# A change to a kernel

A Trainium2 kernel in raw Bass. Each change is traced through the code before it is run; then its result is given, and at the end why.

## The inputs

From the reference program:

~~~python
D_MODEL = 1024
BATCH = 1
SEQ = 512
DEPTH = 2
GRID_W = 64
CTX_LEN = 256
N_MIXERS = 2
N_GLA_LAYERS = (DEPTH + 1) // 2
N_MLA_LAYERS = DEPTH // 2
EPS = 1e-6
GLA_HEADS = 4
GLA_DK = D_MODEL // 2 // GLA_HEADS
GLA_DV = D_MODEL // GLA_HEADS
GLA_GATE_RANK = 16
GLA_GATE_NORMALIZER = 16.0
GLA_CHUNK = 64
GLA_IN = 2 * GLA_HEADS * GLA_DK + 2 * GLA_HEADS * GLA_DV
MLA_HEADS = 8
MLA_NOPE = 128
MLA_ROPE = 64
MLA_QK = MLA_NOPE + MLA_ROPE
MLA_V = 128
MLA_Q_RANK = 384
MLA_KV_RANK = 256
MLA_DOWN = MLA_Q_RANK + MLA_KV_RANK + MLA_ROPE
ROPE_THETA = 10000.0
ROPE_FREQS = MLA_ROPE // 4
Q_BLOCK = 128
D_FF = 2816
CONV_W = 3
HEAD_DIM = 64
SWA_Q_HEADS = 8
SWA_KV_HEADS = 2
WINDOW = 128
BLOCK = 128
DIFF_HEADS = 4
DIFF_QK_DIM = 64
DIFF_V_DIM = 2 * DIFF_QK_DIM
D_FF_2 = ((8 * D_MODEL // 3 + 127) // 128) * 128
CONV_WIDTH = 3
NEG = -1e30
SWA_Q = SWA_Q_HEADS * HEAD_DIM
SWA_KV = SWA_KV_HEADS * HEAD_DIM
DIFF_Q = DIFF_HEADS * 2 * DIFF_QK_DIM
DIFF_V = DIFF_HEADS * DIFF_V_DIM
def setup_inputs(seed=0):
    out = dict(first_inputs(seed))
    for name, value in second_inputs(seed + 1).items():
        if name != "x":
            out[name + "_2"] = value
    return out
def setup_inputs(seed=0):
    import zlib
    import numpy as np
    out = dict(_drawn_inputs(seed))
    spreads = {}
    factors = {'gla_gate_b': 4.126,
     'gla_out_norm': 4.358,
     'mla_q_lora_norm': 8.0,
     'mla_kv_lora_norm': 3.168,
     'mla_q_norm': 8.0,
     'mla_k_norm': 8.0,
     'ffn_conv_b': 3.029,
     'qn_a_2': 8.0,
     'kn_a_2': 8.0,
     'sink_2': 8.0,
     'qn_b_2': 5.516,
     'kn_b_2': 5.922,
     'lk2_2': 4.175,
     'subln_2': 3.916,
     'g_ffn_2': 3.25,
     'conv_b_2': 4.673}
    for name, (base, spread) in spreads.items():
        noise = np.random.default_rng([zlib.crc32(name.encode()), seed]).standard_normal(out[name].shape)
        drawn = base * np.exp(spread * noise) if base else spread * noise
        out[name] = __import__('jax').numpy.asarray(drawn.astype(out[name].dtype))
    for name, factor in factors.items():
        out[name] = (out[name] * factor).astype(out[name].dtype)
    return out
~~~

## The kernel

This version passes the check below. Parts that the changes do not touch are left out, as marked.

~~~python
from contextlib import ExitStack
import numpy as np
import concourse.bass as bass
from concourse import mybir
F32 = mybir.dt.float32
F32R = mybir.dt.float32r
I32 = mybir.dt.int32
ALU = mybir.AluOpType
ACT = mybir.ActivationFunctionType
AX = mybir.AxisListType
P = 128
D = 1024
DT = D // P
NX, NC_ = 512, 256
NT = NX + NC_
SEG_X, SEG_C = (0, NX), (NX, NT)
ALL, ONLY_X = (SEG_X, SEG_C), (SEG_X,)
WIDE = NT + 2
SHIFTED, SHIFTED_X = ((0, WIDE),), ((0, NX + 2),)
# ... lines 20 to 27 left out
NTT = NT // P
LIFT = 20
SLOT = FH * P
ARENA = 32768
RING = 3 * SLOT
# ... lines 33 to 40 stand in the diff
C_ID, C_ONE, C_BLK, C_LAM, C_SEL, C_FIX = 0, 128, 256, 384, 390, 392
PC_COS, PC_SIN, PC_MASK = 128, 640, 1152
# ... lines 43 to 77 left out
    return np.concatenate([fix, gla, axial, plain], axis=1).astype(np.float32)
def wait(eng, point):
    if point is not None:
        eng.wait_ge(*point)
class Counts:
    def __init__(self, sems):
        self.sems, self.n, self.passed = sems, {k: 0 for k in sems}, []
    def at(self, name, lag=0, on=None):
        v = self.n[name] - lag
        return (self.sems[on or name], v) if v > 0 else None
    def next(self, name, by=1):
        self.n[name] += by
        return self.at(name)
    def out(self, name, by=1):
        self.n[name] += by
        self.passed = [*self.passed[-1:], self.at(name)]
        return self.sems[name], by
    def before_last(self):
        return self.passed[0] if len(self.passed) == 2 else None
def columns(w, c, n=P):
    return w[:, c:c + n]
# ... lines 99 to 109 left out
def ffn_tiles(up, down):
    out = []
    for half in range(2):
        for i in range(FH):
            out += [(8, P, lambda g, c=part * FF + (half * FH + i) * P: columns(up(g), c)) for part in range(2)]
        out += [(FH, P, lambda g, r=half * FH * P, c=m * P: columns(down(g)[r:r + FH * P], c)) for m in range(8)]
# ... lines 116 to 129 stand in the diff
        t += [(8, P, lambda g, l=l, c=j * 64: paired(two(g["w_in_2"][l], c, c + 256), 32)) for j in range(4)]
        t += [(8, P, lambda g, l=l, m=m: second_columns(g["w_in_2"][l], m)) for m in range(4, 18)]
        for part in range(2):
# ... lines 133 to 138 stand in the diff
        return ADA_FIRST + b
    return 48 + n // 3 if n % 3 == 0 else 64 + n - n // 3 - 1
def paired_rows(w):
    return np.concatenate([w[a + 64 * j:a + 64 * j + 64] for j in range(4) for a in (0, 256)] + [w[512:]], axis=0)
# ... lines 143 to 176 left out
    return np.concatenate([v, v], axis=1)
# ... lines 178 to 183 left out
    return np.concatenate([v, np.zeros_like(v)], axis=1)
# ... lines 185 to 196 left out
def mla_specs(QN0, QR0, MK0, MV0):
    s = [dict(kind="norm", latent="q", k=3, dmas=2, segs=ONLY_X, half=True, dim=64, gain="qn_rope",
              dst=QR0 + j * NX, rope=QR0 + j * NX) for j in range(4)]
    s += [dict(kind="norm", latent="q", k=3, dmas=1, segs=ONLY_X, half=False, dim=P, gain="qn_nope",
# ... lines 201 to 207 stand in the diff
        return dict(kind="norm", k=8, dmas=dmas, segs=ONLY_X, half=True, dim=64, gain=gain, dst=dst, rope=dst)
    def turned(dst, pitch):
        return dict(kind="turn", k=8, dmas=1, segs=ONLY_X, dst=dst, pitch=pitch)
# ... lines 211 to 216 left out
def build(nc, A, out):
    ctx = ExitStack()
    with ctx:
# ... lines 220 to 226 left out
        WL = sb("w_lo", [P, RING], F32R)
        WH = sb("w_hi", [P, RING], F32R)
        X = sb("X", [P, DT, NT])
        T = sb("temps", [P, 6, NT])
        SQSUM = sb("square_sum", [P, NT])
        CF = sb("fixed_constants", [P, C_FIX])
# ... lines 233 to 251 left out
        START = [0]
# ... lines 253 to 264 left out
        PS = ctx.enter_context(nc.psum_tensor("psum", [P, 8, 512], F32))
# ... lines 266 to 271 left out
        def flat(q):
            return PSF[:, q * 1024:q * 1024 + NT]
# ... lines 274 to 281 left out
        def lin_at(t, segs, slots, upper=0):
            if segs in (SHIFTED, SHIFTED_X) and slots == 4:
                return raw_tile(ALL if segs is SHIFTED else ONLY_X, t - FFN_T[segs is SHIFTED_X])
            if segs is SHIFTED or segs is SHIFTED_X:
                a = t % slots * 1024 + (128 if segs is SHIFTED else 256)
                return PSF[:, a:a + segs[0][1]]
# ... lines 288 to 295 stand in the diff
            return WH[:, PLACE[t]:PLACE[t] + ROWS[t] * P]
        def w_lo(t):
            return WL[:, PLACE[t]:PLACE[t] + ROWS[t] * P]
        def f_(start, size):
            return AF[:, start:start + size]
        def r_(start, size):
            return AR[:, start:start + size]
# ... lines 303 to 318 left out
        V0, W0, QK0, R0, W2_0, Z1_0 = 18432, 0, 12288, 24576, 30720, 31744
# ... lines 320 to 352 left out
        CN0, LC0, QN0, QR0, MK0, MV0, KPE0, PT0 = 3072, 18560, 12288, 10240, 16384, 22528, 28672, 29440
# ... lines 354 to 358 left out
        SCALED = [ADA_IN[:, 0:NX], ADA_IN[:, NX:2 * NX]]
        QA0, KA0, VA0, QB0, KB0, VB0, PT2, E2 = 8192, 10240, 10752, 11264, 13312, 15360, 17408, 19456
        names = """setup_dma x_in0 x_in1 x_in2 x_in3 x_in4 x_in5 x_in6 x_in7 pc_dma w_in0 w_in1 w_in2 w_in3 w_in4 w_in5 ada_in0 ada_in1 ada_in2 ada_in3 ada_in4 ada_in5 ada_in6 ada_in7 rows_in rows_silu block_in0 block_in1 block_in2 block_in3 late_in0 late_in1 out_dma w2_dma
            vt_in ready act_own dve_own w_hi w_lo lin_done free_a free_v
# ... lines 363 to 369 stand in the diff
        def conv_col(kind, l, tap, part, half, i):
            if kind == 1:
# ... lines 372 to 388 left out
        def decay(h, kind):
# ... lines 390 to 395 stand in the diff
            return QK0 + (h + 4 * v) * NT
        def ffn_sum(t):
            return pair((t + (2 if t == FFN_T[0] else 0)) % 4)
# ... lines 399 to 408 left out
        LATENTS = ((3, NX, LC0, 384, CNQ0), (2, NT, LC0 + 3 * NX, 256, CN0), (1, NT, LC0 + 3 * NX + 2 * NT, 64, None))
        E1 = [T[:, 2 + n, :] for n in range(4)]
        KV_ROOT, KPE_ROOT, KPE_SQ = (f_(a, NT) for a in (6144, 9216, 8448))
        KV_BUFS = [X[:, 3 * t:3 * t + 3, NX:NT] for t in range(2)]
        def thirds(ap):
# ... lines 414 to 425 stand in the diff
        PTB = AF[:, PT2:PT2 + 2048].rearrange("p (t q) -> p t q", q=NX)
# ... lines 427 to 435 left out
        def _(sp):
            C = Counts(sems)
            def load(t):
                if FREED[t] > 0:
                    sp.wait_ge(sems["lin_done"], FREED[t])
                src = weights[START[t]:START[t + 1]].rearrange("(p n) -> p n", p=P)
                sp.dma_start(raw(t), src).then_inc(*C.out(f"w_in{t % N_IN}", 16))
# ... lines 443 to 460 left out
            sp.dma_start(f_(C_ROWS[0], 2048), A["c_rows"]).then_inc(*C.out("rows_in", 16))
# ... lines 462 to 466 left out
            for t in range(4, N_TILES):
# ... lines 468 to 471 left out
                if t == FFN_T[0] + 3:
                    sp.dma_start(f_(C_ROWS[1], 2048), A["c_rows"]).then_inc(*C.out("rows_in", 16))
# ... lines 474 to 476 left out
                if t == FFN_T[1]:
                    sp.wait_ge(sems["rope_made"], MLA_ROPES)
# ... lines 479 to 485 left out
        def _(pool):
            C = Counts(sems)
            pool.dma_start(CF[:, :], const[:, 0:C_FIX]).then_inc(*C.out("setup_dma", 16))
            def swap_rows(to, dst, landed):
                for row in range(2):
                    pool.dma_start(to[row:P:2, :], AF[1 - row:P:2, dst:dst + NX]).then_inc(*C.out(landed, 16))
            def swap(dst, made, turned):
                pool.wait_ge(sems["tail_made"], made)
                if turned >= 2:
                    pool.wait_ge(sems["rope_made"], turned)
                swap_rows(ROTATED[turned % 2], dst, f"rot_in{turned % 2}")
            pool.wait_ge(sems["lin_done"], FFN_T[0] + 2)
# ... lines 498 to 501 left out
            pool.wait_ge(sems["kpe_made"], 1)
            swap_rows(KPE_TURNED, KPE0, "kpe_in")
            specs = mla_specs(QN0, QR0, MK0, MV0)
            for n in range(4):
                swap(specs[n]["rope"], n + 1, n)
            specs = second_specs(QA0, KA0, VA0, QB0, KB0, VB0)
# ... lines 508 to 514 left out
        def _(pe):
            C = Counts(sems)
            ident, ones, blk = CF[:, C_ID:C_ID + P], CF[:, C_ONE:C_ONE + P], CF[:, C_BLK:C_BLK + P]
            mm = pe.matmul
            def linear(n, segs, hi, lo, free, slots, ready=None, between=None, upper=0, inside=None, freed=None):
                tiles = range(C.n["lin_done"], C.n["lin_done"] + n)
                for t in tiles:
                    if inside is None:
                        pe.wait_ge(sems["w_lo"], t + 1)
                    wait(pe, C.at(free, lag=slots - 1) if freed is None else freed or None)
                    C.n[free] += 1
                n_k = ROWS[tiles[0]]
                for k in range(n_k):
# ... lines 528 to 530 left out
                    for t in tiles:
                        if inside is not None and k == 0:
                            pe.wait_ge(sems["w_lo"], t + 1)
# ... lines 534 to 537 left out
                        if k == n_k - 1:
                            last.then_inc(*C.out("lin_done"))
# ... lines 540 to 547 left out
            def norm_sum(segs, at=None):
                dst = at if at is not None else ffn_sum(C.n["lin_done"]) if segs is ALL else PS[:, 4, :]
# ... lines 550 to 573 left out
            hi, lo = hi_of(NT), lo_of(NT)
# ... lines 575 to 588 left out
            def ahead_of(k, t):
                if k + 2 < FIRST and t == 0:
                    modulation(k + 2)
# ... lines 592 to 604 stand in the diff
                    return mm(work(d)[:, a:a + n], AF[64 * d:64 * d + 32, W2_0 + h * P:W2_0 + (h + 1) * P],
                              AF[64 * d:64 * d + 32, Z1_0 + a:Z1_0 + a + n], start=True, stop=True)
                part(0, 512, 256).then_inc(*C.out("z_shared"))
                part(0, 0, 512).then_inc(*C.out("z_done"))
                part(1, 256, 512)
# ... lines 610 to 620 stand in the diff
            Vt = AF[:, V0:V0 + 6 * D].rearrange("p (t v) -> p t v", v=D)
            def turn_keys(h):
# ... lines 623 to 629 left out
            def turn_out(h, free):
                pe.wait_ge(*free)
                pe.wait_ge(*C.next("on_made", NTT))
# ... lines 633 to 636 left out
            def gla_scores(h):
                wait(pe, C.at("o_taken"))
                C.n["o_taken"] += 2
                q, k, ks = lambda d: queries(h, d), lambda d: keys(h, d), lambda d: gla_tile(h, 6 + d)
                def at(d, t):
                    return PS[:, d, t * P:(t + 1) * P] if t < 4 else PS[:, 2, d * 256 + (t - 4) * P:d * 256 + (t - 3) * P]
# ... lines 643 to 709 left out
            def ffn(segs, raw=False):
                nt = width(segs)
                hi, lo = (raw_hi, raw_lo) if raw else (wide_of(0), wide_of(1)) if segs is ALL else (hi_of(nt), lo_of(nt))
                a_hi = lambda k, a, n: r_(act_row(k, nt) + a, n)
                a_lo = lambda k, a, n: r_(act_row(FH + k, nt) + a, n)
                upper = 4 if segs is ONLY_X and not raw else 0
                if raw:
                    linear(1, segs, hi, lo, "free_v", 4, progress("raw_done", 8), between=lambda k: norm_sum(segs) if k == 6 else None)
                else:
# ... lines 719 to 725 left out
                    for n, count in enumerate((0, 1, 2, 3) if segs is ALL else (0, 0, 3, 3)):
                        freed = (sems["up_taken"], base + count) if count else ()
# ... lines 728 to 733 left out
            class Tail:
                def __init__(self):
                    self.n = 0
                def stage2(self, spec, behind):
                    par = self.n % 2
                    self.n += 1
                    pe.wait_ge(*C.at("free_a", lag=behind))
                    wait(pe, C.at("tail_sum", lag=1, on="tail_made"))
                    dst = flat(2 + par)
                    if spec["kind"] == "norm":
                        if spec["segs"] is ALL:
                            dst = pair(2 + par)
                        for s, n in pieces(spec["segs"]):
                            last = mm(dst[:, s:s + n], blk if spec["half"] else ones, T[:, par, s:s + n], start=True, stop=True)
                    else:
# ... lines 749 to 759 stand in the diff
            pe.wait_ge(*C.at("free_v", lag=1))
            linear(1, SHIFTED_X, wide_hi, wide_lo, "down_taken", 2, progress("raw_done", 8),
                   between=lambda k: norm_sum(ALL, pair(2)) if k == 6 else None)
            def latent_sum(m):
                if m == 2:
                    pe.wait_ge(*C.next("kpe_squared"))
                    pe.wait_ge(sems["rs_made"], ROOTS_AHEAD + 1)
                else:
                    pe.wait_ge(*C.next("lat_sum"))
                segs = ONLY_X if m == 0 else ALL
                dst = PS[:, 4, :] if m == 0 else pair(2)
                src = KPE_SQ if m == 2 else SQSUM
# ... lines 772 to 780 left out
            specs = mla_specs(QN0, QR0, MK0, MV0)
            def lin(n, s):
                if n == 0:
                    pe.wait_ge(*C.next("cn_done", 3))
                if n == 12:
                    pe.wait_ge(*C.next("cn_done", 2))
                if s["latent"] == "q":
                    h2, l2 = (lambda k, a, m: r_(CNQ0 + k * NX + a, m)), (lambda k, a, m: r_(CNQ0 + 1536 + k * NX + a, m))
                else:
                    h2, l2 = (lambda k, a, m: r_(CN0 + k * NT + a, m)), (lambda k, a, m: r_(CN0 + 1536 + k * NT + a, m))
                linear(1, s["segs"], h2, l2, "free_a", 2)
                if n == 0:
# ... lines 793 to 802 stand in the diff
                return 2 * (n // 8) + n % 2, n // 2 % 4
            def plain(n):
# ... lines 805 to 817 left out
            def turn(n):
# ... lines 819 to 824 left out
            def values(n):
# ... lines 826 to 829 left out
                for t in range(6):
                    last = mm(PS[:, 2 + h % 2, q * P:(q + 1) * P], VM[:, t, h * P:(h + 1) * P], PT1[n % 4][:, t * P:(t + 1) * P],
# ... lines 832 to 842 stand in the diff
                        values(s - 4)
                    if s + 2 < 32:
# ... lines 845 to 851 left out
            specs = second_specs(QA0, KA0, VA0, QB0, KB0, VB0)
# ... lines 853 to 855 left out
            for l in range(2):
                def sums():
                    norm_sum(ONLY_X)
                    pe.wait_ge(*C.next("lam_in"))
                    mm(PS[:, 5, 0:2], ones, ST[:, 32:34], start=True, stop=True).then_inc(*C.out("lam_sum"))
# ... lines 861 to 863 left out
                def taken_from(n):
                    if specs[n]["kind"] == "norm":
                        pe.wait_ge(sems["tail_rs"], normed + sum(s["kind"] == "norm" for s in specs[:n + 1]))
                    else:
                        pe.wait_ge(sems["tail_made"], tails + n + 1)
                def tail(n):
                    pe.wait_ge(sems["free_a"], first + n + 1)
# ... lines 871 to 877 left out
                    last.then_inc(*C.out("tail_sum"))
                def scores(n):
# ... lines 880 to 883 left out
                    if n == 0:
                        pe.wait_ge(sems["rope_made"], turns + 5)
                        pe.wait_ge(sems["tail_made"], tails + 6)
# ... lines 887 to 893 left out
                def turn(n):
# ... lines 895 to 924 left out
                        pe.wait_ge(sems["rope_made"], turns + 10 + j)
# ... lines 926 to 938 left out
                    def at(k):
                        if n == 0 and k == 3:
                            sums()
                        if p is not None:
                            if k == 0:
                                scores(p)
                            if k == 2:
                                turn(p - 1)
                            if k == 4:
                                values(p - 2)
                                scores(p + 1)
                        if n == 17 and k == 3:
                            wide_scores(0)
                        if n and k == (3 if p is None else 5):
                            tail(n - 1)
                        if n == 17 and k == 6:
                            wide_scores(1)
                        if p is not None:
                            if k == 6:
                                turn(p)
                            if k == 7:
                                values(p - 1)
# ... lines 961 to 967 left out
                def turn(n):
# ... lines 969 to 1023 left out
        def _(act):
            C = Counts(sems)
            eps = CF[:, C_LAM + 5:C_LAM + 6]
            def step(out_, in_, func, signal, after=None, **kw):
                wait(act, after or C.before_last())
                act.activation(out_, in_, func, **kw).then_inc(*C.out(signal))
# ... lines 1030 to 1039 left out
            def ahead():
                t = C.n["lin_done"]
                C.n["lin_done"] += 1
                split_to(t + 2)
                if C.n["w_hi"] == t + 3 and t + 3 < N_TILES and FREED[t + 3] < t:
                    split_to(t + 3)
                return t
# ... lines 1047 to 1111 left out
            def ffn_up(kind, l, half, segs):
                nt = width(segs)
                for i in range(FH):
                    raw = kind == 2
                    for part in range(2):
# ... lines 1117 to 1121 left out
                        if kind == 1 or part == 0:
                            src = SCALED[i % 2] if raw else up_at(t, segs)
                            if raw:
                                act.wait_ge(*C.next("raw_scaled"))
                            elif half == 0 and 2 * i + part < FIRST_RAW:
                                src = raw_taken_to(segs, 2 * i + part)
                                act.wait_ge(*C.next("up_taken"))
                                if i == part == 0:
                                    act.wait_ge(sems["h_done"], (3 if segs is ALL else 4) * DT)
# ... lines 1131 to 1134 left out
                            else:
                                act.wait_ge(*C.at("lin_done"))
# ... lines 1137 to 1191 left out
            def silu_rows(n):
                act.wait_ge(*C.next("rows_in", 16))
                step(f_(C_ROWS[n], 2048), f_(C_ROWS[n], 2048), ACT.Silu, "rows_silu")
# ... lines 1195 to 1200 stand in the diff
                    act.wait_ge(sems["mod_made"], FIRST + MIX_BLOCKS)
                if m == 0:
# ... lines 1203 to 1212 stand in the diff
                    load_set(LN_EXP_SET)
                    softplus(0)
# ... lines 1215 to 1280 left out
            def pipeline(specs, slots, latents):
                for n in range(len(specs) + 1):
                    latents(n)
                    if n < len(specs):
                        par, sp_ = n % 2, specs[n]
                        t = ahead()
                        act.wait_ge(*C.at("lin_done"))
                        wait(act, C.at("tail_sum", on="tail_made"))
                        src, nt = lin_at(t, sp_["segs"], slots), width(sp_["segs"])
                        if sp_["kind"] == "norm":
                            step(T[:, par, 0:nt], src, ACT.Square, "act_own")
                            step(T[:, 2 + par, 0:nt], src, ACT.Copy, "free_a")
                        else:
                            step(T[:, par, 0:nt], src, ACT.Copy, "free_a")
                    if n >= 1:
                        par, sp_ = (n - 1) % 2, specs[n - 1]
                        C.n["tail_sum"] += 1
                        if sp_["kind"] == "norm":
                            act.wait_ge(*C.at("tail_sum"))
                            nt = width(sp_["segs"])
                            src = pair(2 + par) if sp_["segs"] is ALL else PS[:, 4 + 2 * par, :]
                            inverse_root(T[:, 4 + par, 0:nt], src, sp_["dim"], "tail_rs")
# ... lines 1303 to 1305 left out
            def squares(m):
                n_t, nt, base, _, _ = LATENTS[m]
                wait(act, C.at("free_a"))
# ... lines 1309 to 1313 left out
            def latent_high(m):
                n_t, nt, _, _, dst = LATENTS[m]
                for t in range(n_t):
# ... lines 1317 to 1319 left out
                    else:
                        step(r_(dst + t * nt, nt), T[:, 3 if t % 2 == 0 else 5, 0:nt], ACT.Copy, "h_hi")
            def latents(n):
                if n == 0:
                    latent_root(1)
                if n == 1:
# ... lines 1326 to 1331 stand in the diff
                segs = ONLY_X if m < 3 else ALL
                for s in segs:
                    part = down_latent(m)[:, s[0]:s[1]]
                    step(part, part, ACT.Identity, "free_a" if s is segs[-1] else "act_own",
# ... lines 1336 to 1346 left out
            def exps(n):
                b = n % 2
                act.wait_ge(*C.next("nm_made"))
                step(E1[n % 4], flat(2 + b), ACT.Exp, "e_made", scale=SC,
                     bias=ST[:, 16 * b + 1:16 * b + 2], accum_out=ST[:, 16 * b + 2:16 * b + 3])
            def turned(n):
                act.wait_ge(*C.next("tp_done"))
                step(PT1[n % 4], flat(0), ACT.Copy, "pt_made")
# ... lines 1355 to 1363 stand in the diff
                    if p > 4 and p % 4 == 1:
                        outputs(2 * (p // 4 - 1) + s % 2)
            residual(ONLY_X, True, UP_ROWS[ONLY_X])
            ffn(1, 1, ONLY_X, mod_shift(1, 1), gain=later_rows(lambda m: v_("g_attn", m)))
            specs = second_specs(QA0, KA0, VA0, QB0, KB0, VB0)
            SC = 0.125
            for l in range(2):
# ... lines 1371 to 1375 left out
                def squared(n):
                    act.wait_ge(*C.next("raw_scaled"))
                    if n >= 2:
                        act.wait_ge(sems["tail_sum"], summed + n - 1)
                    step(T[:, n % 2, 0:NX], T[:, 2 + n % 2, 0:NX], ACT.Square if specs[n]["kind"] == "norm" else ACT.Copy, "free_a")
                def tail_root(n):
                    if specs[n]["kind"] != "norm":
                        return
                    act.wait_ge(sems["tail_sum"], summed + n + 1)
                    if n >= 2:
                        act.wait_ge(sems["tail_made"], tails + n - 1)
                    inverse_root(T[:, 4 + n % 2, 0:NX], PS[:, 0, :], 64, "tail_rs")
                def exps(n):
                    if n >= 16:
                        return
                    q, w = n % 4, window(n % 4)[1] * P
                    act.wait_ge(*C.next("nm_made"))
                    for hf in range(2):
                        e = f_(E2 + q * 1024 + hf * w, w)
                        step(e, e, ACT.Exp, "act_own", scale=SC, bias=ST[:, 16 * q + 4 + hf:16 * q + 5 + hf],
                             accum_out=ST[:, 16 * q + 8 + hf:16 * q + 9 + hf])
                    step(ST[:, 16 * q + 10:16 * q + 12], ST[:, 16 * q + 6:16 * q + 8], ACT.Exp, "e_made")
# ... lines 1398 to 1470 left out
        def _(dve):
            C = Counts(sems)
            def step(op, signal, *args, after=None, **kw):
                wait(dve, after or C.before_last())
                op(*args, **kw).then_inc(*C.out(signal))
            tt, stt, ts, cp = dve.tensor_tensor, dve.scalar_tensor_tensor, dve.tensor_scalar, dve.tensor_copy
# ... lines 1477 to 1479 left out
                    dve.wait_ge(sems["w_hi"], t + 1)
                    step(tt, "w_lo", w_lo(t), raw(t), w_hi(t).bitcast(F32), ALU.subtract)
            def ahead():
                t = C.n["lin_done"]
                C.n["lin_done"] += 1
                split_to(t + 2)
                return t
            def up_norm(segs, gain, shift):
# ... lines 1488 to 1495 left out
                def taken(j):
                    src = raw_tile(segs, j)
                    dve.wait_ge(sems["lin_done"], t + j + 1)
# ... lines 1499 to 1501 left out
                for k in range(DT):
# ... lines 1503 to 1505 left out
                    for s in segs:
                        hi, lo = [wide_of(n)(k, s[0], seg_n(s)) if segs is ALL else (hi_of, lo_of)[n](NX)(k, s[0], seg_n(s)) for n in range(2)]
# ... lines 1508 to 1580 left out
            def ffn_up(kind, l, half, segs):
                nt = width(segs)
                for i in range(FH):
                    raw = kind == 2
                    for part in range(2):
# ... lines 1586 to 1590 left out
                        src = raw_taken_to(segs, 2 * i + part) if first_raw else up_at(t, segs)
                        if raw and part == 0:
                            dve.wait_ge(*C.at("lin_done"))
                            src = SCALED[i % 2]
# ... lines 1595 to 1630 left out
            def one_gain(k):
# ... lines 1632 to 1637 left out
                wait(dve, C.at("dve_own"))
            def gains(l, kd):
                wait(dve, C.at("mod_made"))
# ... lines 1641 to 1673 left out
            for k in range(FIRST):
# ... lines 1675 to 1681 left out
                if k + 1 < FIRST:
                    rows(k + 1)
# ... lines 1684 to 1690 stand in the diff
                    src = gla_tile(h, d) if h else key_gates(h, d)
                    step(stt, "z_taken", key_gates(h, d), work(d), 0.0, src, ALU.min, ALU.subtract)
# ... lines 1693 to 1727 left out
            for t in range(24):
                if 2 <= t <= MIX_BLOCKS // 2 + 1:
# ... lines 1730 to 1739 stand in the diff
                if t in (21, 22):
                    running_sum(0, t - 21)
# ... lines 1742 to 1790 left out
            dve.wait_ge(sems["lin_done"], 25)
# ... lines 1792 to 1823 left out
            def rotate(dst, key=False):
                r = (C.n["rope_made"] - 1) % 2
                dve.wait_ge(*C.next("kpe_in" if key else f"rot_in{r}", 32))
# ... lines 1827 to 1829 left out
            def pipeline(specs, latents):
                for n in range(len(specs) + 1):
                    latents(n)
                    if n < len(specs):
                        ahead()
                    if 1 <= n <= len(specs):
                        par, s_ = (n - 1) % 2, specs[n - 1]
                        C.n["tail_sum"] += 1
                        nt = width(s_["segs"])
                        if s_["kind"] == "norm":
                            dve.wait_ge(*C.next("tail_rs"))
                            step(stt, "tail_made", f_(s_["dst"], nt), T[:, 2 + par, 0:nt], v_(s_["gain"]), T[:, 4 + par, 0:nt],
                                 ALU.mult, ALU.mult)
                        else:
                            dve.wait_ge(*C.at("tail_sum"))
                            rows = AF[:, s_["dst"]:s_["dst"] + nt // P * s_["pitch"]].rearrange("p (t v) -> p t v", v=s_["pitch"])[:, :, 0:P]
                            step(cp, "tail_made", rows, flat(2 + par)[:, 0:nt].rearrange("p (t v) -> p t v", v=P))
                    if n >= ROPE_LAG and specs[n - ROPE_LAG].get("rope") is not None:
                        rotate(specs[n - ROPE_LAG]["rope"])
            dve.wait_ge(*C.next("rs_made"))
            def taken(m):
                t = C.n["lin_done"] - 1
                src = lin_at(t, SHIFTED_X if m < 3 else SHIFTED, 2)
                dve.wait_ge(*C.at("lin_done"))
# ... lines 1854 to 1858 left out
            def latent_sum(m):
                nt, n_t = NX if m == 0 else NT, 3 - m
                dve.wait_ge(*C.next("lat_sq", n_t))
# ... lines 1862 to 1864 left out
            def latent(m):
                n_t, nt, base, _, dst = LATENTS[m]
# ... lines 1867 to 1873 left out
            def latents(n):
                _, nt, base, _, dst = LATENTS[1]
# ... lines 1876 to 1882 left out
                if n == 2:
                    for t in range(2):
                        dve.wait_ge(*C.next("h_hi"))
                        a = dst + t * nt
                        step(tt, "cn_done", thirds(r_(a + 1536, nt)), KV_BUFS[t], thirds(r_(a, nt).bitcast(F32)), ALU.subtract)
# ... lines 1888 to 1893 stand in the diff
                if m == 2:
                    latent_sum(0)
                if m == 3:
                    latent(0)
# ... lines 1898 to 1901 left out
            def negated_max(n):
                b = n % 2
                if b == 0:
                    dve.wait_ge(*C.next("sc_done"))
                step(dve.reduce_max, "dve_own", ST[:, 16 * b:16 * b + 1], flat(2 + b), AX.X)
                step(ts, "nm_made", ST[:, 16 * b + 1:16 * b + 2], ST[:, 16 * b:16 * b + 1], -SC, None, ALU.mult, after=C.at("dve_own"))
            def probs(n):
                b = n % 2
                dve.wait_ge(*C.next("e_made"))
                step(dve.reciprocal, "dve_own", ST[:, 16 * b + 3:16 * b + 4], ST[:, 16 * b + 2:16 * b + 3])
                step(ts, "p_made", E1[n % 4], E1[n % 4], ST[:, 16 * b + 3:16 * b + 4], None, ALU.mult, after=C.at("dve_own"))
            def low(h):
# ... lines 1914 to 1920 stand in the diff
                    negated_max(2 * p + 1)
# ... lines 1922 to 1930 left out
            specs = second_specs(QA0, KA0, VA0, QB0, KB0, VB0)
            one = lambda m, s: G1S[:, 0:1]
            dve.wait_ge(*C.next("pc_dma", 16))
            for l in range(2):
# ... lines 1935 to 1959 left out
                def probs(n):
                    e, s, w, _ = stats(n)
                    dve.wait_ge(*C.next("e_made"))
                    step(tt, "dve_own", ST[:, s + 12:s + 14], ST[:, s + 8:s + 10], ST[:, s + 10:s + 12], ALU.add)
                    step(dve.reciprocal, "dve_own", ST[:, s + 12:s + 14], ST[:, s + 12:s + 14], after=C.at("dve_own"))
                    step(tt, "p_made", e, e, ST[:, s + 12:s + 14].rearrange("p (h o) -> p h o", o=1).broadcast_to([P, 2, w]), ALU.mult,
                         after=C.at("dve_own"))
# ... lines 1967 to 1970 left out
                def scaled(n):
                    dve.wait_ge(sems["lin_done"], t0 + n + 1)
                    step(tt, "raw_scaled", halves(T[:, 2 + n % 2, 0:NX]), halves(lin_at(t0 + n, ONLY_X, 2, t0)), RS, ALU.mult,
                         after=C.at("tail_made") if n >= 2 else None)
                def tail(n):
                    s_ = specs[n]
                    if s_["kind"] == "norm":
                        dve.wait_ge(*C.next("tail_rs"))
                        step(stt, "tail_made", f_(s_["dst"], NX), T[:, 2 + n % 2, 0:NX], v_(s_["gain"], l), T[:, 4 + n % 2, 0:NX],
                             ALU.mult, ALU.mult)
                    else:
                        dve.wait_ge(sems["tail_sum"], tails + n + 1)
# ... lines 1983 to 2073 left out
~~~

## The check

Each version is built for the chip and then run in the instruction-level simulator with its race detector on. The run must end, and the outputs must be finite and agree with the reference within bounds. A version can fail by a data race, a semaphore race, a deadlock, NaN or inf, wrong values, a read of memory that it has not written, or a refusal by the build. The simulator fills memory that was never written with NaN and refuses most reads of bytes that still belong to an earlier tile. The race detector takes semaphore waits and drains, with what follows from them, as order. Queue order serves between TensorE's matmuls and transposes, except in the row-tile case below; on another engine it does not order a compute instruction's write after an earlier compute instruction's read, whatever the distance. It also counts as data races, when nothing orders them, two engines on one PSUM bank and 32-partition quadrant, reads included; two matmuls from different row tiles of one tiling mode into one bank and quadrant; and two Pool instructions in which different Q7 cores both read or both write the same 16 partitions, the cores being counted from each operand's start partition. A wait on an engine's compute instruction covers its earlier compute instructions. Most reads of SBUF or PSUM bytes last written under another tensor's name are refused, padding included.

## Change 1, to the kernel above

~~~diff
--- before.py
+++ after.py
@@ -33,8 +33,9 @@
 N_IN = 6
 GLA_OUT = 25
 ADA_FIRST, ADA_STEPS, FIRST = 16, 96, 8
-FFN_T = (33, 135)
-PACKED = ((0, 25), (93, 136), (195, 229), (289, 323))
+FFN_T = (33, 129)
+PACKED = ((0, 25), (93, 130), (189, 223), (283, 317))
+V_T = FFN_T[1] - 10
 LN_EXP_SET = 6
 SILU_SET = 18
 LAMBDA_INIT = [0.8 - 0.6 * float(np.exp(-0.3 * l)) for l in range(2)]
@@ -116,14 +117,17 @@
     return out
 def weight_tiles():
     t = [(8, P, lambda g: apart(g["gla_gate_w1"][0, 0], g["gla_gate_w1"][0, 1]))]
-    t += [(8, P, lambda g, c=m * P: columns(g["gla_w_in"][0], c)) for m in range(24)]
+    t += [(8, P, lambda g, c=m * P: columns(g["gla_w_in"][0], c)) for m in range(8)]
+    t += [(8, P, lambda g, r=c * 2 * P, v=D + u * NX: columns(g["gla_w_in"][0][r:r + 2 * P], v, NX)) for u in range(2) for c in range(4)]
+    t += [(8, P, lambda g, c=m * P: columns(g["gla_w_in"][0], c)) for m in range(16, 24)]
     t += [(8, P, lambda g, c=m * P: columns(g["gla_w_out"][0], c)) for m in range(8)]
     t += ffn_tiles(lambda g: g["ffn_w_up"][0], lambda g: g["ffn_w_down"][0])
     t += [(8, P, lambda g, c=m * P: columns(g["mla_w_down"][0], c)) for m in range(5)]
     t += [(8, P, lambda g: paired(two(g["mla_w_down"][0], 640, 640), 16))]
     t += [(3, P, lambda g, c=j * 384 + 128: paired(two(g["mla_w_uq"][0], c, c + 192), 16)) for j in range(4)]
     t += [(3, P, lambda g, c=h * 192: columns(g["mla_w_uq"][0], c)) for h in range(8)]
-    t += [(2, P, lambda g, c=h * 256 + o: columns(g["mla_w_ukv"][0], c)) for o in (0, 128) for h in range(8)]
+    t += [(2, P, lambda g, c=h * 256: columns(g["mla_w_ukv"][0], c)) for h in range(8)]
+    t += [(8, P, lambda g, u=u: value_columns(g["mla_w_ukv"][0], u)) for u in range(2)]
     t += [(8, P, lambda g, c=m * P: columns(g["mla_w_out"][0], c)) for m in range(8)]
     t += ffn_tiles(lambda g: g["ffn_w_up"][1], lambda g: g["ffn_w_down"][1])
     for l in range(2):
@@ -133,6 +137,8 @@
             t += [(4, P, lambda g, l=l, r=part * 512, c=m * P: columns(paired_rows(g["w_out_2"][l])[r:r + 512], c)) for m in range(8)]
         t += ffn_tiles(lambda g, l=l: g["w_up_2"][l], lambda g, l=l: g["w_down_2"][l])
     return t
+def value_columns(w, u):
+    return np.concatenate([columns(w, h * 256 + 128) for h in range(4 * u, 4 * u + 4)], axis=1)
 def vector_rows(b):
     n = b - 32
     if n < 0:
@@ -201,7 +207,6 @@
                dst=QN0 + h * NX) for h in range(8)]
     s += [dict(kind="norm", latent="kv", k=2, dmas=1, segs=ALL, half=False, dim=P, gain="kn_nope",
                dst=MK0 + h * NT) for h in range(8)]
-    s += [dict(kind="turn", latent="kv", k=2, dmas=1, segs=ALL, dst=MV0 + h * P, pitch=D) for h in range(8)]
     return s
 def second_specs(QA0, KA0, VA0, QB0, KB0, VB0):
     def normed(dst, gain, dmas=1):
@@ -288,8 +293,8 @@
             if segs is ALL:
                 return pair((t + upper + (2 if FFN_T[0] <= t < FFN_T[0] + 60 else 0)) % slots)
             if slots == 4:
-                return PS[:, upper + t % 4, :]
-            return PS[:, (upper + 2 * (t - upper)) % 4, :] if upper else PS[:, 2 * (t % 2), :]
+                return PS[:, upper + (t - FFN_T[1] + 3) % 4, :]
+            return PS[:, (2 * t - upper - FFN_T[1] + 3) % 4, :] if upper else PS[:, 2 * (t % 2), :]
         def raw(t):
             return RAW[:, PLACE[t]:PLACE[t] + ROWS[t] * P]
         def w_hi(t):
@@ -363,7 +368,7 @@
             tr_done cs_made ada_done ada_turned rows_made mod_made res_sq sq_added sum_done rs_made t_made h_hi h_done
             vt_done z_shared z_done z_taken l_made b_made exps_made ends_made ks_made lk_made qk_made q2_made kt_done kt_made sc_done mt_made
             state_done upd o_done o_taken sq_made on_made ot_done ot_taken gated u_made silu_made prod_made act_hi act_ready
-            tail_sum tail_rs tail_made rot_in0 rot_in1 kpe_in rope_made down_taken up_taken lat_sq lat_sum kpe_squared cn_done kpe_made
+            tail_sum tail_rs tail_made rot_in0 rot_in1 kpe_in rope_made down_taken v_done v_even v_odd up_taken lat_sq lat_sum kpe_squared cn_done kpe_made
             nm_made e_made p_made tp_done pt_made pv_done y_hi y_done od_made
             lam_in lam_sum lam_exp sub_rs zero_made raw_hi raw_done raw_scaled dve_gate""".split()
         sems = {n: ctx.enter_context(nc.semaphore(n)) for n in names}
@@ -390,6 +395,8 @@
             return DEC[:, h % 2, kind * 2 * NCH:(kind + 1) * 2 * NCH].rearrange("p (d c) -> p d c", d=2)
         def tile_decay(h):
             return DEC[:, h % 2, 6 * NCH:7 * NCH].rearrange("p (d t) -> p d t", d=2)
+        def gla_value_bank(u, r):
+            return PS[:, ((4, 5, 6, 7, 2, 3), (0, 1, 4, 5, 6, 7))[u][r], :]
         def r_tile(h, v):
             return R0 + (2 * h + v) * NT
         def y_tile(h, v):
@@ -414,12 +421,18 @@
             return ap.rearrange("p (a b) -> p a b", a=3)
         ROOTS_AHEAD = 4
         DOWN_RS = X[:, 0:3, NX:NT]
+        def value_bank(i):
+            return PS[:, (2, 3, 0, 1)[i % 4], :]
+        def value_ready(i):
+            return (sems["lin_done"], V_T + 1 + i // 6) if i % 6 == 5 else (sems["v_done"], i + int(i < 5))
+        def value_rows(i):
+            return f_(MV0 + i % 6 * D + i // 6 * NX, NX)
         def down_latent(m):
             return f_(LC0 + (m * NX if m < 3 else 3 * NX + (m - 3) * NT), NX if m < 3 else NT)
         def down_shift(m):
             return ST[:, 48 + 2 * m:50 + 2 * m]
         MLA_ROPES, ROPES, ROPE_LAG = 5, 13, 4
-        MLA_TAILS = 28
+        MLA_TAILS = 20
         KPE_TURNED = f_(8448, NX)
         ROTATED = [ADA_IN[:, 0:NX], ADA_IN[:, NX:2 * NX]]
         PT1 = [AF[:, PT0 + i * NT:PT0 + (i + 1) * NT] for i in range(4)]
@@ -592,13 +605,28 @@
                 if k + 2 < FIRST and t == 2:
                     turn_modulation(k + 2)
             linear(3, ALL, hi, lo, "free_a", 4, progress("h_done", 8), inside=ahead_of)
-            def turn_v(s, behind):
-                pe.wait_ge(*C.at("free_a", lag=behind))
-                wait(pe, C.at("vt_done"))
-                C.n["vt_done"] += 1
-                for t in range(6):
-                    last = pe.transpose(flat(2)[:, t * P:(t + 1) * P], T[:, s, t * P:(t + 1) * P], ident)
-                last.then_inc(*C.out("tr_done"))
+            def values_tile(u, c):
+                t = C.n["lin_done"]
+                pe.wait_ge(sems["w_lo"], t + 1)
+                for r in range(NTT):
+                    if c == 0:
+                        if u == 0 and r == 4:
+                            pe.wait_ge(*C.at("free_a", lag=1))
+                        if u == 1 and r == 0:
+                            pe.wait_ge(*C.at("free_a"))
+                        if u == 1 and r >= 2:
+                            pe.wait_ge(sems["vt_done"], r - 1)
+                    rows = slice(r * P, (r + 1) * P)
+                    for k in range(2):
+                        w = slice(k * NX, (k + 1) * NX)
+                        h, l = hi(2 * c + k)[:, rows], lo(2 * c + k)[:, rows]
+                        mm(gla_value_bank(u, r), h, w_hi(t)[:, w], start=(c == 0 and k == 0), stop=False)
+                        mm(gla_value_bank(u, r), l, w_hi(t)[:, w], start=False, stop=False)
+                        last = mm(gla_value_bank(u, r), h, w_lo(t)[:, w], start=False, stop=(c == 3 and k == 1))
+                    if r == NTT - 1:
+                        last.then_inc(*C.out("lin_done"))
+                    elif c == 3:
+                        last.then_inc(*C.out("tr_done"))
             def decays(h):
                 wait(pe, C.at("kt_made"))
                 def part(d, a, n):
@@ -610,11 +638,14 @@
                 pe.wait_ge(*C.at("z_shared"))
                 part(1, 0, 256).then_inc(*C.out("z_done"))
             for m in range(2, 24):
+                if 8 <= m <= 15:
+                    values_tile((m - 8) // 4, (m - 8) % 4)
+                    continue
+                if m in (16, 17):
+                    pe.wait_ge(sems["vt_done"], 6 if m == 16 else 8)
                 linear(1, ALL, hi, lo, "free_a", 2)
-                if 9 <= m <= 16:
-                    turn_v((m - 1) % 2, 1)
                 if m == 18:
-                    pe.wait_ge(*C.at("vt_done"))
+                    pe.wait_ge(*C.next("vt_done", 2 * NTT))
                     pe.wait_ge(*C.next("w2_dma", 16))
                     decays(0)
             pe.wait_ge(*C.at("free_a"))
@@ -749,11 +780,13 @@
                         for t in range(width(spec["segs"]) // P):
                             last = pe.transpose(dst[:, t * P:(t + 1) * P], T[:, par, t * P:(t + 1) * P], ident)
                     last.then_inc(*C.out("tail_sum"))
-            def pipeline(specs, lin):
+            def pipeline(specs, lin, beside):
                 tail = Tail()
                 for n in range(len(specs) + 1):
                     if n < len(specs):
                         lin(n, specs[n])
+                    else:
+                        beside()
                     if n >= 1:
                         tail.stage2(specs[n - 1], int(n < len(specs)))
             wide_hi, wide_lo = raw_of(DOWN_ROWS, 0), raw_of(DOWN_ROWS, 1)
@@ -793,10 +826,26 @@
                     latent_sum(2)
                 if n == 1:
                     pe.wait_ge(sems["rs_made"], ROOTS_AHEAD + 2)
-            pipeline(specs, lin)
-            pe.wait_ge(*C.at("tail_sum", on="tail_made"))
-            pe.wait_ge(sems["rope_made"], MLA_ROPES)
-            pe.wait_ge(*C.at("free_a"))
+            def value_row(i):
+                t = C.n["lin_done"]
+                if i % 6 == 0:
+                    pe.wait_ge(sems["w_lo"], t + 1)
+                if i < 4:
+                    pe.wait_ge(*C.at("free_a", lag=int(i < 2)))
+                else:
+                    pe.wait_ge(sems["v_odd" if i % 2 else "v_even"], i // 2 - 1)
+                a = CN0 + i % 6 * P
+                for k in range(2):
+                    w = slice(k * NX, (k + 1) * NX)
+                    rows_hi, rows_lo = r_(a + k * NT, P), r_(a + 1536 + k * NT, P)
+                    mm(value_bank(i), rows_hi, w_hi(t)[:, w], start=(k == 0), stop=False)
+                    mm(value_bank(i), rows_lo, w_hi(t)[:, w], start=False, stop=False)
+                    last = mm(value_bank(i), rows_hi, w_lo(t)[:, w], start=False, stop=(k == 1))
+                last.then_inc(*C.out("lin_done" if i % 6 == 5 else "v_done"))
+            def first_values():
+                value_row(0)
+                value_row(1)
+            pipeline(specs, lin, first_values)
             VM = AF[:, MV0:MV0 + 6 * D].rearrange("p (t v) -> p t v", v=D)
             first = C.n["nm_made"]
             def block_of(n):
@@ -832,11 +881,20 @@
                               start=(t == 0), stop=(t == 5))
                 if q == 3:
                     last.then_inc(*C.out("pv_done"))
+            for i in range(2, 6):
+                value_row(i)
+            pe.wait_ge(*C.at("tail_sum", on="tail_made"))
+            pe.wait_ge(sems["rope_made"], MLA_ROPES)
             plain(0)
             plain(1)
             rotated(0)
+            for i in range(6, 12):
+                value_row(i)
             for p in range(18):
                 for s in (2 * p, 2 * p + 1):
+                    if s == 2:
+                        pe.wait_ge(*C.next("v_even", 6))
+                        pe.wait_ge(*C.next("v_odd", 6))
                     if 2 <= s < 34:
                         turn(s - 2)
                     if s >= 4:
@@ -1195,6 +1253,11 @@
             silu_rows(0)
             for m in range(25):
                 t = ahead()
+                if 9 <= m <= 16:
+                    for r in range(NTT if m in (12, 16) else 0):
+                        act.wait_ge(*(C.next("tr_done") if r < NTT - 1 else C.at("lin_done")))
+                        step(f_(V0 + r * D + (m - 9) // 4 * NX, NX), gla_value_bank((m - 9) // 4, r), ACT.Copy, "vt_done")
+                    continue
                 act.wait_ge(*C.at("lin_done"))
                 src = lin_at(t, ALL, 4 if m < 3 else 2)
                 if m == 17:
@@ -1203,10 +1266,6 @@
                     step(f_(Z1_0, NT), src, ACT.Identity, "free_a", bias=v_("gate_one"))
                 elif m <= 8:
                     step(f_(QK0 + (m - 1) * NT, NT), src, ACT.Copy, "free_a")
-                elif m <= 16:
-                    if m >= 11:
-                        act.wait_ge(*C.next("tr_done"))
-                    step(T[:, (m - 1) % 2, :], src, ACT.Copy, "free_a")
                 else:
                     step(f_(R0 + (m - 17) * NT, NT), src, ACT.Silu, "free_a")
                 if m == 19:
@@ -1326,6 +1385,12 @@
                     latent_root(2)
                 if n == 2:
                     latent_high(1)
+                if n == 20:
+                    ahead()
+                    value_row(0)
+            def value_row(i):
+                act.wait_ge(*value_ready(i))
+                step(value_rows(i), value_bank(i), ACT.Copy, "v_even")
             for m in range(6):
                 ahead()
                 act.wait_ge(*C.next("down_taken"))
@@ -1355,9 +1420,17 @@
             def outputs(h):
                 act.wait_ge(*C.next("pv_done"))
                 step(r_(h * NX, NX), PS[:, 2 + h % 2, :], ACT.Copy, "y_hi")
+            value_row(2)
+            value_row(4)
+            ahead()
+            exps(0)
+            value_row(6)
+            exps(1)
+            value_row(8)
+            value_row(10)
             for p in range(18):
                 for s in (2 * p, 2 * p + 1):
-                    if s < 32:
+                    if 2 <= s < 32:
                         exps(s)
                     if 2 <= s < 34:
                         turned(s - 2)
@@ -1684,7 +1757,6 @@
                 first_low(k)
                 if k == 6:
                     split_to(3)
-            Vt = AF[:, V0:V0 + 6 * D].rearrange("p (t v) -> p t v", v=D)
             def log_gates(h):
                 for d in range(2):
                     dve.wait_ge(*C.next("l_made"))
@@ -1730,10 +1802,6 @@
                     modulation(2 * t - 4)
                     modulation(2 * t - 3)
                 ahead()
-                if 10 <= t <= 17:
-                    dve.wait_ge(*C.next("tr_done"))
-                    step(cp, "vt_done", Vt[:, :, (t - 10) * P:(t - 9) * P],
-                         flat(2).rearrange("p (t v) -> p t v", v=P))
                 if t == 20:
                     log_gates(0)
                     dve.wait_ge(*C.next("pc_dma", 16))
@@ -1888,6 +1956,12 @@
                 if n == ROPE_LAG:
                     dve.wait_ge(*C.next("pc_dma", 16))
                     rotate(KPE0, True)
+                if n == 20:
+                    ahead()
+                    value_row(1)
+            def value_row(i):
+                dve.wait_ge(*value_ready(i))
+                step(cp, "v_odd", value_rows(i), value_bank(i))
             for m in range(6):
                 ahead()
                 taken(m)
@@ -1914,7 +1988,17 @@
                 dve.wait_ge(*C.next("y_hi"))
                 step(tt, "y_done", r_(8 * NX + h * NX, NX), PS[:, 2 + h % 2, :], r_(h * NX, NX).bitcast(F32), ALU.subtract)
             C.n["sc_done"] = 3 * GH
-            for p in range(18):
+            value_row(3)
+            value_row(5)
+            ahead()
+            negated_max(0)
+            negated_max(1)
+            value_row(7)
+            probs(0)
+            value_row(9)
+            probs(1)
+            value_row(11)
+            for p in range(1, 18):
                 ended = 2 * (p // 4 - 1) if p > 4 and p % 4 == 1 else None
                 if p < 16:
                     negated_max(2 * p)
~~~

### Trace

1. Hunks in order.
   - Constants: `FFN_T`, `PACKED` and new `V_T`.
   - `weight_tiles`: GLA value tiles become eight [256,512] slices; sixteen MLA kv tiles become eight plus two `value_columns` tiles.
   - `mla_specs`: eight turn specs dropped.
   - `lin_at`: bank offsets now taken from `FFN_T[1]`.
   - Names: `v_done`, `v_even`, `v_odd`. Helpers: `gla_value_bank`, `value_bank`, `value_ready`, `value_rows`. `MLA_TAILS` becomes 20.
   - PE: `values_tile` replaces `turn_v`; MLA gains `value_row` and new waits.
   - ACT: twelve GLA copies on `vt_done`, even MLA rows, exps 0 and 1 hoisted.
   - DVE: GLA turn copies removed, odd MLA rows added, p=0 peeled.

2. Tile counts. 1+24+8 = 33, plus 60 gives 93. MLA is now 5+1+4+8+8+2+8 = 36, so 129. Down tiles are 93..98, specs 99..118, values 119 and 120, which equals `V_T = 129 - 10`. The later `PACKED` entries all move by 6. Numbering agrees.

3. Do shifted tiles change banks? With four slots the old index was (t+6)%4 = (t+2)%4; the new is (t-126)%4, the same. With `upper` as a start tile t0, the old was (2n+t0+6)%4; the new is (2n+t0-126)%4, the same since 132 divides by 4. Plain `2 * (t % 2)` and `w_in{t % N_IN}` are unmoved by 6.

4. GLA value shapes. `w_hi(t)` is 1024 columns, cut into two [128,512] movings; the stationary is `hi(2*c+k)[:, rows]`, 128 by 128. Output is 512 fp32, one bank. Tile c holds rows 256c..256c+255, matching k = 2c, 2c+1. Two left-out items matter: the packing code, which must lay a [256,512] array as two 512-wide blocks, and whether `hi_of` accepts one argument. Neither is guessed at.

5. GLA banks, u=0: 4,5,6,7,2,3. Tile 2 used pair 2 (banks 4,5); tile 4's `free_a` lag 1 waits for 3, so that is drained. At tile 9 `free_a` is counted to 9. Row 4 waits for 8, so tile 7 (7%2=1, banks 2,3) is taken. Banks 6 and 7 have no earlier printed user in the m loop; earlier modulation users are left out.

6. GLA banks, u=1: 0,1,4,5,6,7. Row 0 waits `free_a` 9, so tile 8 (banks 0,1) is taken. Rows 2,3,4,5 wait `vt_done` 1,2,3,4, the copies of u=0 rows 0..3 in banks 4..7. All partial sums over c stay in their own bank, with start only at c=0, k=0. By the Trainium skill's PSUM page a start clears only its own bank's bits, so the interleaved groups are independent.

7. Tile 17 takes banks 2,3: `vt_done` 6 covers u=0 rows 4,5. Tile 18 takes banks 0,1: `vt_done` 8 covers u=1 rows 0,1. At m=18, `C.next("vt_done", 2 * NTT)` is 12, the ACT total. That also covers V before its PE reads and banks 4..7 before `decays(0)`.

8. Signals. `tr_done` rises once for rows 0..4 at c=3, giving 5 then 10; row 5 uses `lin_done`. ACT at m=12 waits `tr_done` 1..5, then `lin_done` 13, which is tile 12's increment. At m=16 it waits 6..10, then 17. PE writes one bank while ACT reads another.

9. Could ACT overwrite something in V that DVE still uses, since DVE was the writer before? V is 18432..24575. ACT's first write follows PE tile 12, which needed `w_lo` 13, issued by DVE at t=10 after its modulation for that t. The wait `mod_made >= FIRST + MIX_BLOCKS` before the tile-17 write at R0 suggests the rows live there. `C_ROWS` is left out; no printed line puts it in V.

10. Stall in GLA? ACT's `ahead` at m=12 splits tile 14 before its waits, and DVE does not wait for `vt_done`. PE tile 13 row 2 needs ACT copy 1, which needs only tile 12. It proceeds.

11. MLA first rows. `value_bank` cycles 2,3,0,1. At pipeline n=20, rows 0,1 wait `free_a` lag 1, meaning tile 117 (banks 2,3). Rows 2,3 wait for all, meaning tile 118 (banks 0,1). Row 4 waits `v_even` 1, row 5 `v_odd` 1, row 6 `v_even` 2, row 7 `v_odd` 2, row 10 `v_even` 4 (row 6), row 11 `v_odd` 4 (row 7). Each is the copy four rows earlier, in the same bank.

12. `value_ready`: rows 0..4 wait `v_done` 1..5, row 5 `lin_done` 120, rows 6..10 `v_done` 6..10, row 11 `lin_done` 121. PE increments exactly so.

13. Stall in MLA? ACT at n=20 does `ahead` (t=119), splitting through tile 121. The ring is 33 rows; 119..121 take 24 plus at most 7 of wrap waste, so tile 121 cannot need 119 freed. The second `ahead` (t=120) can need tile 119 freed, so `lin_done` 120. PE row 5 needs only `v_odd` 1, given by DVE at its own n=20. ACT takes rows 2 and 4 first. This closes too.

14. Hoisted softmax. PE issues plain(0), plain(1), rotated(0) after row 5. DVE takes rows 3, 5, `ahead`, then both maxima. ACT exps(0) waits `nm_made`, then row 6. PE row 10 waits for that row 6, and DVE row 7 precedes probs(0). No cycle. Scores sit in banks 4..7, away from value banks; `tail_made` 20 follows the last root's read of them. exps write T[2], T[3]; `nm_made` covers DVE's earlier tail reads.

15. Turns use banks 0,1. At s=2 PE waits `v_even` 6 and `v_odd` 6, the full totals, so rows 10,11 are drained and VM is complete before `values`.

16. Memory. `value_rows` spans 22528..28671, below `KPE0` at 28672 and above the latents' end at 22400. Operands are CN0 plus k*768 and 1536 for the low part, as `lin` reads them, behind `cn_done`. Low outputs start at 4096 inside CN0's range, but they need `pv_done`, issued after all value rows.

17. Removed waits. The final PE `free_a` wait is still met in stage2 with behind 0 and in rows 2,3. Tails total 4+8+8 = 20 = `MLA_TAILS`. Both split engines count 20+2 tiles, so the next is 121.

18. Weighing: no printed line yields a fault. The riskiest new access is the reuse of banks 4..7 by u=1, closed by `pe.wait_ge(sems["vt_done"], r - 1)`; in MLA it is the four-bank cycle, closed by the `v_odd`/`v_even` wait. The open risk is left-out packing of 512-wide tiles, which would show as wrong values. The forecast is a pass.

Verdict before the run: it passes the check (chance of passing: 80 in 100).

### Result

The version passed the check. It also gave the right result on a Trainium2 chip.

## Why change 1 passed

A near version failed with a data race:

~~~text
PsumBankConflict: PSUM bank conflict (core 0): PE WRITE(psum) and the earlier DVE READ(psum) both use PSUM bank 1, partitions 0-31, and nothing orders them: the earlier instruction is DVE instruction #1438 and engine PE is only synchronized with DVE instructions through #1437.
[cut]
~~~

From that version to this one:

~~~diff
--- before.py
+++ after.py
@@ -295,5 +295,5 @@
             if slots == 4:
                 return PS[:, upper + (t - FFN_T[1] + 3) % 4, :]
-            return PS[:, (upper + 2 * (t - upper)) % 4, :] if upper else PS[:, 2 * (t % 2), :]
+            return PS[:, (2 * t - upper - FFN_T[1] + 3) % 4, :] if upper else PS[:, 2 * (t % 2), :]
         def raw(t):
             return RAW[:, PLACE[t]:PLACE[t] + ROWS[t] * P]
~~~

The easiest place to break is the bank choice in `lin_at`. The six removed MLA tiles move `FFN_T[1]` from 135 to 129, so every later tile number drops by 6. The slots-2 branch with `upper` as start tile t0 (`lin_at(t0 + n, ONLY_X, 2, t0)`) depends on t0 itself: its old form gives (2n + t0) % 4. For l = 0, t0 goes from 195 to 189. The original kernel therefore began in bank 3 and alternated 3, 1; the near version, keeping `(upper + 2 * (t - upper)) % 4`, began in bank 1 and alternated 1, 3. For l = 1 the starts are 1 originally (289) and 3 in the near version (283).

The line `(2 * t - upper - FFN_T[1] + 3) % 4` adds -126, which is 2 modulo 4, and restores 3 and 1. The waits around it were written for that order.

The near run reports a PE write against an unordered DVE read in bank 1, with PE synchronized only through #1437 and the read being #1438. The likely writer is the first tile at 189; the message names neither tile, and the bank's previous reader is left out. The deciding rule comes from the check and the message: two engines on one PSUM bank and quadrant need an order. The Trainium skill's PSUM page calls the overlap a hardware collision. The near version on a chip: not run.

The trace in hindsight. The forecast was right. Step 3 decided it: with t0 as start tile, the original gives (2n+t0+6)%4 and the new line (2n+t0-126)%4, which differ by 132, a multiple of 4. That is exactly the expression the near version lacked. Recounted: 33+60=93, plus 36 is 129; -126 is 2 modulo 4.

Step 3 shows that the banks match the original, but does not follow the neighbouring reader of bank 1; step 18 ranks other accesses as riskier. Steps 4 and 9 rested on left-out lines: the packing of the 512-wide tiles, the one-argument `hi_of`, and where `C_ROWS` lies. The correct result in the simulator and on the chip settles the packing doubt for these inputs.

To carry over. When a change alters how many tiles precede a phase, recompute every PSUM bank derived from an absolute tile number or start tile, for the first tile of each later phase, and compare it with the order the existing waits assume.
